# A change to a kernel

A Trainium2 kernel in Tile for eight cores. Each change is traced through the code before it is run; then its result is given, and at the end why.

## The inputs

From the reference program:

~~~python
D_MODEL = 2048
BATCH = 1
SEQ = 256
DEPTH = 1
CHUNK = 64
EPS = 1e-6
M_HEADS = 8
M_QK_DIM = 128
M_V_DIM = D_MODEL // M_HEADS
M_CONV = 4
M_QK = M_HEADS * M_QK_DIM
M_V = M_HEADS * M_V_DIM
A_HEADS = 32
A_KV_HEADS = 4
A_HEAD_DIM = D_MODEL // A_HEADS
A_Q = A_HEADS * A_HEAD_DIM
A_KV = A_KV_HEADS * A_HEAD_DIM
WINDOW = 128
WINDOW_CHUNKS = WINDOW // CHUNK
P_HEADS = 8
P_KEYS = 128
P_EXPERTS = P_KEYS * P_KEYS
P_TOPK = 16
P_QDIM = 256
P_HALF = P_QDIM // 2
P_TOKEN_BLOCK = 128
IN_SPLITS = (M_QK, M_QK, M_V, M_V, M_HEADS, M_HEADS, A_Q, A_KV, A_KV, D_MODEL, D_MODEL)
N_IN = M_QK * 2 + M_V * 2 + M_HEADS * 2 + A_Q + A_KV * 2 + D_MODEL * 2
kernel_name = "hybrid_mlstm_swa_sink_peer_block"
_drawn_inputs = setup_float32
def setup_float32(seed: int = 0) -> dict:
    key = jax.random.key(0)
    ks = jax.random.split(key, 20)
    f32 = jnp.float32
    L = DEPTH
    def nrm(k, shape, scale):
        return jax.random.normal(k, shape, f32) * scale
    return {
        'x': jax.random.normal(ks[0], (BATCH, SEQ, D_MODEL), f32),
        'norm1_w': 1.0 + nrm(ks[1], (L, D_MODEL), 0.02),
        'w_in': nrm(ks[2], (L, D_MODEL, N_IN), D_MODEL ** -0.5),
        'conv_w': nrm(ks[3], (L, M_CONV, 2 * M_QK), M_CONV ** -0.5),
        'b_igate': nrm(ks[4], (L, M_HEADS), 0.1),
        'b_fgate': 3.0 + 3.0 * jax.random.uniform(ks[5], (L, M_HEADS), f32),
        'mlstm_norm_w': 1.0 + nrm(ks[6], (L, M_V_DIM), 0.02),
        'q_norm_w': 1.0 + nrm(ks[7], (L, A_HEAD_DIM), 0.02),
        'k_norm_w': 1.0 + nrm(ks[8], (L, A_HEAD_DIM), 0.02),
        'sinks': nrm(ks[9], (L, A_HEADS), 0.5),
        'w_proj_m': nrm(ks[10], (L, M_V, D_MODEL), M_V ** -0.5),
        'w_proj_a': nrm(ks[11], (L, A_Q, D_MODEL), A_Q ** -0.5),
        'w_out': nrm(ks[12], (L, D_MODEL, D_MODEL), D_MODEL ** -0.5),
        'norm2_w': 1.0 + nrm(ks[13], (L, D_MODEL), 0.02),
        'w_peer_q': nrm(ks[14], (L, D_MODEL, P_HEADS * P_QDIM), D_MODEL ** -0.5),
        'sub_keys': nrm(ks[15], (L, 2, P_KEYS, P_HALF), P_HALF ** -0.5),
        'expert_u': nrm(ks[16], (L, P_EXPERTS, D_MODEL), D_MODEL ** -0.5),
        'expert_v': nrm(ks[17], (L, P_EXPERTS, D_MODEL), P_HEADS ** -0.5),
    }
def setup_float32(seed=0):
    import zlib
    import numpy as np
    out = dict(_drawn_inputs(seed))
    spreads = {}
    factors = {'b_igate': 64.0,
     'mlstm_norm_w': 10.242,
     'q_norm_w': 8.0,
     'k_norm_w': 7.537,
     'sinks': 8.0,
     'norm2_w': 8.895}
    for name, (base, spread) in spreads.items():
        noise = np.random.default_rng([zlib.crc32(name.encode()), seed]).standard_normal(out[name].shape)
        drawn = base * np.exp(spread * noise) if base else spread * noise
        out[name] = __import__('jax').numpy.asarray(drawn.astype(out[name].dtype))
    for name, factor in factors.items():
        out[name] = (out[name] * factor).astype(out[name].dtype)
    return out
def setup_inputs():
    return {k: jnp.asarray(v).astype(jnp.bfloat16) for k, v in setup_float32(0).items()}
~~~

## The kernel

This version passes the check below.

~~~python
from contextlib import ExitStack
from concourse import mybir
import concourse.bass as bass
ACT = mybir.ActivationFunctionType
ALU = mybir.AluOpType
AX = mybir.AxisListType
BF = mybir.dt.bfloat16
HF = mybir.dt.float16
F32 = mybir.dt.float32
U16 = mybir.dt.uint16
GROUPS = [list(range(8))]
EPS = 1e-6
KB = 1024
def input_shard_spec():
    ax = ("core_a", "core_b", "hbm")
    return {
        "expert_u": (None, ax, None),
        "expert_v": (None, ax, None),
        "w_proj_m": (None, None, ax),
        "w_proj_a": (None, None, ax),
        "w_peer_q": (None, None, ax),
        "sinks": (None, ax),
        "b_igate": (None, ax),
        "b_fgate": (None, ax),
    }
def kernel(tc, ins, outs):
    nc = tc.nc
    V, A, PE, PL, SP = nc.vector, nc.scalar, nc.tensor, nc.gpsimd, nc.sync
    out = outs[0]
    es = ExitStack()
    big = es.enter_context(tc.sbuf_pool(name="big", bufs=1))
    cst = es.enter_context(tc.sbuf_pool(name="cst", bufs=1))
    ptr = es.enter_context(tc.psum_pool(name="ptr", bufs=2))
    pmm = es.enter_context(tc.psum_pool(name="pmm", bufs=6))
    def at(shape, dt, kb, name):
        return big.tile(shape, dt, name=name, offset=int(kb * KB))
    cur = {"scr": 35 * KB}
    def scr(shape, dt, name, zone="scr"):
        n = 1
        for d in shape[1:]:
            n *= d
        n *= 4 if dt == F32 else 2
        n = (n + 31) // 32 * 32
        o = cur[zone]
        cur[zone] = o + n
        return big.tile(shape, dt, name=name, offset=o)
    def mm(name="mm", shape=(128, 512), dt=F32):
        return pmm.tile(list(shape), dt, name=name, tag="mm")
    def trt(shape, name="tr", dt=HF):
        return ptr.tile(list(shape), dt, name=name, tag="tr")
    ET = mybir.EngineType
    SYNC = mybir.DependencyInfo(mybir.DependencyClass.Sync, mybir.DependencyReason.DATA)
    def after(inst, dep):
        tc.add_manual_dep(getattr(inst, "ins", inst), getattr(dep, "ins", dep).name, SYNC, reason="load order")
        return inst
    pid = nc.partition_id()
    es.enter_context(tc.manual_schedule(engines={ET.PE, ET.Activation, ET.DVE, ET.SP, ET.Pool}))
    uT = [at([128, 8, 4, 32, 2], BF, 4 * j, f"uT{j}") for j in range(16)]
    us = {}
    wqk = at([128, 16, 256], BF, 64, "wqk")
    wvm = at([128, 16, 256], BF, 72, "wvm")
    wom = at([128, 16, 256], BF, 80, "wom")
    wqa = at([128, 16, 256], BF, 88, "wqa")
    wkv = at([128, 16, 128], BF, 96, "wkv")
    wif = at([128, 16, 16], BF, 100, "wif")
    wg = [at([128, 16, 256], BF, 100.5, "wgm"), at([128, 16, 256], BF, 108.5, "wga")]
    xt = at([128, 2, 2048], BF, 128, "xt")
    xnT = at([128, 16, 256], HF, 136, "xnT")
    hall = [at([128, 8, 512], HF, 144, "hmall"), at([128, 8, 512], HF, 152, "haall")]
    wpj = [at([128, 16, 256], BF, 160, "wpm"), at([128, 16, 256], BF, 168.5, "wpa")]
    xown = cst.tile([128, 2, 256], BF, name="xown")
    xh = xt[:].bitcast(HF)
    ident = cst.tile([128, 128], BF, name="ident")
    idh = cst.tile([128, 128], HF, name="idh")
    identf = cst.tile([128, 128], F32, name="identf")
    onesf = cst.tile([128, 128], F32, name="onesf")
    tri = scr([128, 128], F32, "tri")
    mbig = scr([128, 128], BF, "mbig")
    io2 = cst.tile([128, 128, 2], HF, name="io2")
    io16 = cst.tile([128, 16], HF, name="io16")
    epst = cst.tile([128, 1], F32, name="epst")
    stg = scr([16, 128], BF, "stg")
    stgb = scr([16, 128], BF, "stgb")
    smol = cst.tile([128, 6], BF, name="smol")
    skn = scr([128, 2, 128], BF, "skn")
    zer = scr([128, 128], BF, "zer")
    V.memset(ident[:], 0.0)
    V.memset(zer[:], 0.0)
    V.memset(stgb[:], 0.0)
    V.memset(epst[:], EPS)
    V.memset(onesf[:], 1.0)
    V.memset(mbig[:], 0.0)
    xin = ins["x"][0].rearrange("(b p) d -> p b d", p=128)
    win = ins["w_in"][0].rearrange("(k p) c -> p k c", p=128)
    kp = lambda ap: ap.rearrange("(k p) c -> p k c", p=128)
    uin = ins["expert_u"][0].rearrange("(j p) d -> p j d", p=128)
    vin = ins["expert_v"][0].rearrange("(j p) d -> p j d", p=128)
    def uload(j):
        us[j] = at([128, 8, 512], BF, 117 if j % 2 == 0 else 184.5, f"us{j}")
        src = ins["expert_u"][0][256 * j:256 * j + 256, :].rearrange("(g y) (a d) -> a y g d", y=32, a=4)
        return [SP.dma_start(out=us[j][32 * a:32 * a + 32, :, :], in_=src[a]) for a in range(4)]
    def ut(j):
        for h in range(2):
            V.transpose(out=uT[2 * j + h][:].rearrange("p b g y m -> p g b (y m)").bitcast(F32),
                        in_=us[j][:, 4 * h:4 * h + 4, :].bitcast(F32).rearrange("p g (b x) -> p g b x", x=32))
    SP.dma_start(out=xt[:, 0, :], in_=xin[:, 0, :])
    SP.dma_start(out=xt[:, 1, :], in_=xin[:, 1, :])
    A.preload_act_table_set("natural_log_exp_and_others")
    A.dma_start(out=stg[:], in_=ins["norm1_w"][0].rearrange("(k p) -> k p", p=128))
    A.dma_start(out=stgb[4:12, :], in_=ins["conv_w"][0].rearrange("j (a c) -> j a c", a=2)[:, :, bass.ds(pid * 128, 128)])
    A.dma_start(out=stgb[12:13, 0:64], in_=ins["q_norm_w"][0:1, :])
    A.dma_start(out=stgb[13:14, 0:64], in_=ins["k_norm_w"][0:1, :])
    PL.affine_select(out=ident[:], in_=ident[:], pattern=[[-1, 128]], compare_op=ALU.not_equal, fill=1.0, base=0, channel_multiplier=1)
    PL.dma_start(out=smol[:, 0:1], in_=ins["b_igate"][0].partition_broadcast(128))
    PL.dma_start(out=smol[:, 1:2], in_=ins["b_fgate"][0].partition_broadcast(128))
    PL.dma_start(out=smol[:, 2:6], in_=ins["sinks"][0].partition_broadcast(128))
    n2row = scr([1, 256], BF, "n2row")
    PL.dma_start(out=n2row[:].rearrange("o (a c) -> o a c", a=4), in_=ins["norm2_w"].rearrange("o (a r c) -> o a r c", a=4, r=8)[:, :, bass.ds(pid, 1), :].rearrange("o a r c -> o a (r c)"))
    PL.dma_start(out=stgb[2:4, :], in_=ins["mlstm_norm_w"][0].rearrange("(k p) -> k p", p=128))
    SP.dma_start(out=wif[:], in_=win[:, :, 6144:6160])
    SP.dma_start(out=wqa[:], in_=win[:, :, bass.ds(pid * 256 + 6160, 256)])
    kvh = pid // 2
    SP.dma_start(out=wkv[:, :, 0:64], in_=win[:, :, bass.ds(kvh * 64 + 8208, 64)])
    SP.dma_start(out=wkv[:, :, 64:128], in_=win[:, :, bass.ds(kvh * 64 + 8464, 64)])
    SP.dma_start(out=wqk[:, :, 0:128], in_=win[:, :, bass.ds(pid * 128, 128)])
    SP.dma_start(out=wqk[:, :, 128:256], in_=win[:, :, bass.ds(pid * 128 + 1024, 128)])
    SP.dma_start(out=wvm[:], in_=win[:, :, bass.ds(pid * 256 + 2048, 256)])
    SP.dma_start(out=wom[:], in_=win[:, :, bass.ds(pid * 256 + 4096, 256)])
    SP.dma_start(out=wg[1][:], in_=win[:, :, bass.ds(pid * 256 + 10768, 256)])
    SP.dma_start(out=wg[0][:], in_=win[:, :, bass.ds(pid * 256 + 8720, 256)])
    SP.dma_start(out=skn[:], in_=ins["sub_keys"][0].rearrange("c k h -> k c h"))
    for b in range(2):
        SP.dma_start(out=xown[:, b, :].rearrange("p (a c) -> p a c", a=4), in_=xin[:, b, :].rearrange("p (a r c) -> p a r c", a=4, r=8)[:, :, bass.ds(pid, 1), :].rearrange("p a r c -> p a (r c)"))
    uload(0)
    SP.dma_start(out=wpj[1][:], in_=kp(ins["w_proj_a"][0]))
    SP.dma_start(out=wpj[0][:], in_=kp(ins["w_proj_m"][0]))
    PL.affine_select(out=tri[:], in_=onesf[:], pattern=[[1, 128]], compare_op=ALU.is_ge, fill=0.0, base=0, channel_multiplier=-1)
    PL.affine_select(out=mbig[:], in_=mbig[:], pattern=[[1, 128]], compare_op=ALU.is_ge, fill=1e30, base=0, channel_multiplier=-1)
    PL.iota(io2[:], pattern=[[1, 128], [0, 2]], base=0, channel_multiplier=0, allow_small_or_imprecise_dtypes=True)
    PL.iota(io16[:], pattern=[[1, 16]], base=0, channel_multiplier=0, allow_small_or_imprecise_dtypes=True)
    dmy = cst.tile([128, 8], F32, name="dmy")
    ss = cst.tile([128, 2, 2], F32, name="ss")
    sst = cst.tile([128, 2], F32, name="sst")
    lg = cst.tile([128, 2], F32, name="lg")
    rs1 = cst.tile([128, 2], F32, name="rs1")
    jnk = at([128, 1024], BF, 178.5, "jnk")
    jnk2 = at([128, 1024], BF, 60, "jnk2")
    V.tensor_copy(idh[:], ident[:])
    jnk3 = at([128, 1024], BF, 62, "jnk3")
    for b in range(2):
        A.activation(jnk[:], xt[:, b, 0:1024], ACT.Square, accum_out=ss[:, b, 0:1])
        V.scalar_tensor_tensor(out=(jnk2, jnk3)[b][:], in0=xt[:, b, 1024:2048], scalar=1.0, in1=xt[:, b, 1024:2048], op0=ALU.mult, op1=ALU.mult, accum_out=ss[:, b, 1:2])
        V.tensor_tensor(out=sst[:, b:b + 1], in0=ss[:, b, 0:1], in1=ss[:, b, 1:2], op=ALU.add)
        A.activation(lg[:, b:b + 1], sst[:, b:b + 1], ACT.Ln, scale=1.0 / 2048, bias=epst[:])
        A.activation(rs1[:, b:b + 1], lg[:, b:b + 1], ACT.Exp, scale=-0.5)
    for b in range(2):
        V.tensor_scalar(out=xh[:, b, :], in0=xt[:, b, :], scalar1=rs1[:, b:b + 1], scalar2=None, op0=ALU.mult)
    wu = mm("wu")
    NW = 44
    for i in range(NW):
        PE.matmul(wu[:, 0:128], lhsT=ident[:], rhs=(ident if i == 0 else zer)[:], start=(i == 0), stop=(i == NW - 1))
    vt = trt([128, 16], "vt", BF)
    PE.transpose(vt[:], stg[:], ident[0:16, 0:16])
    vec = cst.tile([128, 32], F32, name="vec")
    V.tensor_copy(vec[:, 0:16], vt[:])
    for q in range(8):
        t = trt([128, 2, 256], "xtr")
        for kk in range(2):
            k = 2 * q + kk
            for b in range(2):
                PE.transpose(t[:, kk, b * 128:b * 128 + 128], xh[:, b, k * 128:k * 128 + 128], idh[:])
        for kk in range(2):
            k = 2 * q + kk
            if q not in (1, 3, 6):
                V.tensor_scalar(out=xnT[:, k, :], in0=t[:, kk, :], scalar1=vec[:, k:k + 1], scalar2=None, op0=ALU.mult)
            else:
                A.mul(xnT[:, k, :], t[:, kk, :], vec[:, k:k + 1])
    V.tensor_copy(identf[:], wu[:, 0:128])
    io1 = cst.tile([128, 16, 2], HF, name="io1")
    V.tensor_copy(io1[:], io2[:, bass.ds(pid * 16, 16), :])
    def nat(o, w, lo=0, n=128):
        for k in range(16):
            PE.matmul(o, lhsT=xnT[:, k, lo:lo + n], rhs=w[:, k, :], start=(k == 0), stop=(k == 15))
    def trn(o, w, c0):
        for k in range(16):
            PE.matmul(o, lhsT=w[:, k, c0:c0 + 128], rhs=xnT[:, k, :], start=(k == 0), stop=(k == 15))
    class Exchange:
        def __init__(self, *dsts):
            self.dsts = dsts
            self.cm = tc.collective(replica_groups=GROUPS, shared_outs=list(dsts), sems=len(dsts))
            self.cc = self.cm.__enter__()
            self.mark = PL.memset(dmy[:], 0.0)
            self.n = 0
        def send(self, src, pat="R p f -> S p R f", a2a=False):
            i = self.n
            self.n += 1
            r = self.cc.sems[i]
            kw = {"rearrange": pat} if a2a else {"repeat": pat}
            inc = self.cc.remote_dma_broadcast_einops(self.dsts[i], src, remote_sem=r, **kw)
            self.cc.wait_inc(r, inc, acquire=[self.dsts[i]])
            if self.n == len(self.dsts):
                self.cm.__exit__(None, None, None)
    gp = mm("gp")
    for b in range(2):
        nat(gp[:, b * 16:b * 16 + 16], wif, b * 128)
    gt = cst.tile([128, 2, 2], F32, name="gt")
    for j in range(2):
        V.tensor_scalar(out=gt[:, j, :], in0=gp[:, 0:32].rearrange("p (b c) -> p b c", b=2)[:, :, bass.ds(pid + 8 * j, 1)].rearrange("p b c -> p (b c)"),
                        scalar1=smol[:, j:j + 1], scalar2=None, op0=ALU.add)
    fab = cst.tile([128, 2], F32, name="fab")
    V.scalar_tensor_tensor(out=fab[:], in0=gt[:, 1, :], scalar=-1.0, in1=gt[:, 1, :], op0=ALU.mult, op1=ALU.max)
    A.activation(fab[:], fab[:], ACT.Exp, scale=-1.0)
    A.activation(fab[:], fab[:], ACT.Ln, bias=1.0)
    lf = cst.tile([128, 2], F32, name="lf")
    V.scalar_tensor_tensor(out=lf[:], in0=gt[:, 1, :], scalar=0.0, in1=fab[:], op0=ALU.min, op1=ALU.subtract)
    qp = mm("qp")
    for b in range(2):
        nat(qp[:, b * 256:b * 256 + 256], wqa, b * 128)
    sq = scr([128, 512], F32, "sq")
    A.activation(sq[:], qp[:], ACT.Square)
    n10 = cst.tile([128, 10], F32, name="n10")
    V.tensor_reduce(out=n10[:, 0:8], in_=sq[:].rearrange("p (a d) -> p a d", d=64), axis=AX.X, op=ALU.add)
    Fp = mm("Fp")
    PE.matmul(Fp[:, 0:1], lhsT=tri[:], rhs=lf[:, 0:1], start=True, stop=True)
    PE.matmul(Fp[:, 1:2], lhsT=onesf[:], rhs=lf[:, 0:1], start=True, stop=False)
    PE.matmul(Fp[:, 1:2], lhsT=tri[:], rhs=lf[:, 1:2], start=False, stop=True)
    Fs = cst.tile([128, 2], F32, name="Fs")
    V.tensor_copy(Fs[:], Fp[:, 0:2])
    av = cst.tile([128, 2], F32, name="av")
    V.tensor_tensor(out=av[:], in0=gt[:, 0, :], in1=Fs[:], op=ALU.subtract)
    kv = mm("kv")
    for b in range(2):
        nat(kv[:, b * 128:b * 128 + 128], wkv, b * 128)
    nat(kv[:, 256:320], wkv[:, :, 64:128], 64)
    ar = mm("ar")
    for b in range(2):
        PE.transpose(ar[0:1, b * 128:b * 128 + 128], av[:, b:b + 1], identf[:])
    vt2 = trt([128, 16], "vt2", BF)
    PE.transpose(vt2[:], stgb[:], ident[0:16, 0:16])
    V.tensor_copy(vec[:, 16:32], vt2[:])
    n2p = trt([128, 2, 2], "n2p", BF)
    for m in range(2):
        PE.transpose(n2p[:, m, 0:1], n2row[:].rearrange("o (q m) -> o m q", m=2)[:, m, :], ident[0:1, 0:1])
    V.tensor_copy(vec[:, 16:18], n2p[:, :, 0])
    kqs = cst.tile([64, 1], F32, name="kqs")
    V.scalar_tensor_tensor(out=kqs[:], in0=vec[0:64, 28:29], scalar=0.125, in1=vec[0:64, 29:30], op0=ALU.mult, op1=ALU.mult)
    mln = cst.tile([128, 2], F32, name="mln")
    V.tensor_scalar(out=mln[:], in0=vec[:, 18:20], scalar1=0.5, scalar2=None, op0=ALU.mult)
    cdg = at([128, 8, 128], BF, 176.5, "cdg")
    for j in range(8):
        V.tensor_scalar(out=cdg[:, j, :], in0=ident[:], scalar1=vec[:, 20 + 2 * (j % 4) + j // 4:21 + 2 * (j % 4) + j // 4], scalar2=None, op0=ALU.mult)
    j4 = scr([128, 64], BF, "j4")
    for b in range(2):
        A.activation(j4[:], kv[:, b * 128:b * 128 + 64], ACT.Square, accum_out=n10[:, 8 + b:9 + b])
    A.activation(n10[:], n10[:], ACT.Ln, scale=1.0 / 64, bias=epst[:])
    A.activation(n10[:], n10[:], ACT.Exp, scale=-0.5)
    arow = scr([1, 256], F32, "arow")
    V.tensor_copy(arow[:], ar[0:1, 0:256])
    mrow = scr([1, 256], F32, "mrow")
    V.tensor_tensor_scan(out=mrow[:], data0=arow[:], data1=arow[:], initial=0.0, op0=ALU.max, op1=ALU.max)
    kn = scr([128, 2, 64], HF, "kn")
    for b in range(2):
        V.tensor_scalar(out=kn[:, b, :], in0=kv[:, b * 128:b * 128 + 64], scalar1=n10[:, 8 + b:9 + b], scalar2=None, op0=ALU.mult)
    qn = scr([128, 8, 64], HF, "qn")
    V.tensor_tensor(out=qn[:], in0=qp[:].rearrange("p (a d) -> p a d", d=64), in1=n10[:, 0:8].unsqueeze(2).to_broadcast([128, 8, 64]), op=ALU.mult)
    vd = scr([128, 3, 2, 64], HF, "vd")
    for j, c0 in ((0, 64), (1, 256), (2, 192)):
        A.copy(vd[:, j, :, :], kv[:, c0:c0 + 64].unsqueeze(1).to_broadcast([128, 2, 64]))
    qk = mm("qk")
    trn(qk[:, 0:256], wqk, 0)
    Mb = mm("Mb")
    PE.matmul(Mb[:, 0:128], lhsT=onesf[0:1, :], rhs=mrow[:, 0:128], start=True, stop=False)
    PE.matmul(Mb[:, 0:128], lhsT=ident[:], rhs=mbig[:], start=False, stop=True)
    PE.matmul(Mb[:, 128:256], lhsT=onesf[0:1, :], rhs=mrow[:, 128:256], start=True, stop=True)
    PE.matmul(Mb[:, 256:384], lhsT=onesf[0:1, :], rhs=mrow[:, 128:256], start=True, stop=False)
    PE.matmul(Mb[:, 256:384], lhsT=ident[:], rhs=mbig[:], start=False, stop=True)
    for b in range(2):
        PE.matmul(Mb[:, 384 + b:385 + b], lhsT=mrow[:, b * 128:b * 128 + 128], rhs=onesf[0:1, 0:1], start=True, stop=True)
    kt = trt([64, 256], "kt")
    for b in range(2):
        PE.transpose(kt[:, b * 128:b * 128 + 128], kn[:, b, :], idh[:])
    kTa = scr([64, 256], HF, "kTa")
    V.tensor_scalar(out=kTa[:], in0=kt[:], scalar1=kqs[:], scalar2=None, op0=ALU.mult)
    qt = trt([64, 4, 256], "qt")
    for h in range(4):
        for b in range(2):
            PE.transpose(qt[:, h, b * 128:b * 128 + 128], qn[:, b * 4 + h, :], idh[:])
    qTa = scr([64, 4, 256], HF, "qTa")
    V.tensor_copy(qTa[:], qt[:])
    flo = cst.tile([128, 2], F32, name="flo")
    V.scalar_tensor_tensor(out=flo[:], in0=Mb[:, 384:386], scalar=-1.0, in1=Fs[:], op0=ALU.mult, op1=ALU.subtract)
    V.tensor_scalar(out=flo[:], in0=flo[:], scalar1=20.0, scalar2=None, op0=ALU.min)
    A.activation(flo[:], flo[:], ACT.Exp)
    DT = scr([128, 384], F32, "DT")
    A.activation(DT[:, 0:256], Mb[:, 0:256], ACT.Exp, scale=-1.0, bias=av[:, 0:1])
    A.activation(DT[:, 256:384], Mb[:, 256:384], ACT.Exp, scale=-1.0, bias=av[:, 1:2])
    trn(qk[:, 256:512], wqk, 128)
    cin = scr([128, 2, 259], HF, "cin")
    V.memset(cin[:, :, 0:3], 0.0)
    V.tensor_copy(cin[:, :, 3:259], qk[:].rearrange("p (a t) -> p a t", a=2))
    pes = []
    for b in range(2):
        Lp = mm("Lp")
        L = Lp[:].rearrange("p (h s) -> p h s", h=4)
        for h in range(4):
            if b == 0:
                PE.matmul(L[:, h, :], lhsT=qTa[:, h, 0:128], rhs=kTa[:, 0:128], start=True, stop=True)
            else:
                PE.matmul(L[0:64, h, :], lhsT=qTa[:, h, 128:192], rhs=kTa[:, 64:192], start=True, stop=True)
                PE.matmul(L[64:128, h, :], lhsT=qTa[:, h, 192:256], rhs=kTa[:, 128:256], start=True, stop=True)
        if b == 0:
            V.memset(L[0:64, :, 64:128], -1e30)
        mx = scr([128, 4], F32, f"mx{b}")
        V.tensor_reduce(out=mx[:], in_=L, axis=AX.X, op=ALU.max)
        V.tensor_tensor(out=mx[:], in0=mx[:], in1=smol[:, 2:6], op=ALU.max)
        se = scr([128, 4], F32, f"se{b}")
        V.tensor_tensor(out=se[:], in0=smol[:, 2:6], in1=mx[:], op=ALU.subtract)
        V.tensor_scalar(out=mx[:], in0=mx[:], scalar1=-1.0, scalar2=None, op0=ALU.mult)
        pe = scr([128, 4, 128], HF, f"pe{b}")
        zz = scr([128, 4], F32, f"zz{b}")
        for h in range(4):
            A.activation(pe[:, h, :], L[:, h, :], ACT.Exp, bias=mx[:, h:h + 1], accum_out=zz[:, h:h + 1])
        A.activation(se[:], se[:], ACT.Exp)
        pes.append((pe, zz, se))
    vau = scr([128, 2, 257], HF, "vau")
    V.memset(vau[:, :, 256:257], 1.0)
    vp = mm("vp")
    nat(vp[:, 0:256], wvm, 0)
    cv = mm("cv")
    for a in range(2):
        for j in range(4):
            PE.matmul(cv[:, a * 256:a * 256 + 256], lhsT=cdg[:, 4 * a + j, :], rhs=cin[:, a, j:j + 256], start=(j == 0), stop=(j == 3))
    th = scr([128, 512], F32, "th")
    A.activation(th[:], cv[:], ACT.Tanh, scale=0.5)
    for b in range(2):
        pe, zz, se = pes[b]
        V.tensor_tensor(out=zz[:], in0=zz[:], in1=se[:], op=ALU.add)
        V.reciprocal(zz[:], zz[:])
        for h in range(4):
            V.tensor_scalar(out=pe[:, h, :], in0=pe[:, h, :], scalar1=zz[:, h:h + 1], scalar2=None, op0=ALU.mult)
    qkT = scr([128, 512], HF, "qkT")
    V.scalar_tensor_tensor(out=qkT[:], in0=th[:], scalar=1.0, in1=cv[:], op0=ALU.add, op1=ALU.mult)
    nat(vp[:, 256:512], wvm, 128)
    hT = [scr([128, 512], HF, "hmT"), scr([128, 512], HF, "haT")]
    pTs = []
    for b in range(2):
        pe = pes[b][0]
        pt = trt([128, 4, 128], "pt")
        for h in range(4):
            PE.transpose(pt[:, h, :], pe[:, h, :], idh[:])
        pT = scr([128, 4, 128], HF, f"pT{b}")
        V.tensor_copy(pT[:], pt[:])
        pTs.append(pT)
    A.copy(vau[:, :, 0:256], vp[:].rearrange("p (b c) -> p b c", b=2))
    op_ = mm("op")
    nat(op_[:, 0:256], wom, 0)
    for b in range(2):
        pT = pTs[b]
        Op = mm("Op")
        O = Op[:].rearrange("p (h t) -> p h t", h=4)
        if b == 0:
            PE.matmul(Op[:], lhsT=vd[:, 0, :, :], rhs=pT[:], start=True, stop=True)
        else:
            PE.matmul(O[:, :, 0:64], lhsT=vd[:, 1, :, :], rhs=pT[:, :, 0:64], start=True, stop=True)
            PE.matmul(O[:, :, 64:128], lhsT=vd[:, 2, :, :], rhs=pT[:, :, 64:128], start=True, stop=True)
        for e in range(2):
            eng = V.tensor_copy if e else A.copy
            eng(hT[1][e * 64:e * 64 + 64, :].rearrange("p (j t) -> p j t", j=2)[:, :, b * 128:b * 128 + 128],
                Op[e * 64:e * 64 + 64, :].rearrange("p (j e t) -> p j e t", j=2, e=2)[:, :, e, :])
    x_ha = Exchange(hall[1][:])
    x_ha.send(hT[1][:])
    x_hm = Exchange(hall[0][:])
    Sp = mm("Sp")
    PE.matmul(Sp[:, 0:256], lhsT=qkT[:, 256:384], rhs=qkT[:, 0:256], start=True, stop=True)
    PE.matmul(Sp[:, 256:384], lhsT=qkT[:, 384:512], rhs=qkT[:, 128:256], start=True, stop=True)
    PT = scr([128, 384], HF, "PT")
    V.scalar_tensor_tensor(out=PT[:], in0=Sp[:, 0:384], scalar=0.25 * 128 ** -0.5, in1=DT[:], op0=ALU.mult, op1=ALU.mult)
    nat(op_[:, 256:512], wom, 128)
    so = scr([128, 512], F32, "so")
    A.activation(so[:], op_[:], ACT.Tanh, scale=0.5)
    V.tensor_scalar(out=so[:], in0=so[:], scalar1=1.0, scalar2=None, op0=ALU.add)
    hn = scr([128, 512], HF, "hn")
    st4 = cst.tile([128, 2, 4], F32, name="st4")
    nps = []
    for b in range(2):
        np_ = mm("np_")
        nps.append(np_)
        PE.matmul(np_[:, 0:257], lhsT=PT[:, b * 128:b * 128 + 128], rhs=vau[:, 0, :], start=True, stop=(b == 0))
        if b == 1:
            PE.matmul(np_[:, 0:257], lhsT=PT[:, 256:384], rhs=vau[:, 1, :], start=False, stop=True)
        j3 = scr([128, 256], BF, f"j3{b}")
        A.activation(j3[:], np_[:, 0:256], ACT.Square, scale=1.0 / 16, accum_out=st4[:, b, 0:1])
        V.tensor_copy(st4[:, b, 1:2], np_[:, 256:257])
    V.scalar_tensor_tensor(out=st4[:, :, 1:2], in0=st4[:, :, 1:2], scalar=-1.0, in1=st4[:, :, 1:2], op0=ALU.mult, op1=ALU.max)
    V.tensor_tensor(out=st4[:, :, 1:2], in0=st4[:, :, 1:2], in1=flo[:].unsqueeze(2), op=ALU.max)
    V.scalar_tensor_tensor(out=st4[:, :, 2:3], in0=st4[:, :, 1:2], scalar=EPS, in1=st4[:, :, 1:2], op0=ALU.mult, op1=ALU.mult)
    V.scalar_tensor_tensor(out=st4[:, :, 2:3], in0=st4[:, :, 2:3], scalar=1e-18, in1=st4[:, :, 0:1], op0=ALU.max, op1=ALU.add)
    A.preload_act_table_set("natural_log_exp_and_others")
    A.activation(st4[:, :, 3:4], st4[:, :, 2:3], ACT.Ln)
    A.activation(st4[:, :, 3:4], st4[:, :, 3:4], ACT.Exp, scale=-0.5)
    for b in range(2):
        V.scalar_tensor_tensor(out=hn[:, b * 256:b * 256 + 256], in0=nps[b][:, 0:256], scalar=st4[:, b, 3:4], in1=so[:, b * 256:b * 256 + 256], op0=ALU.mult, op1=ALU.mult)
    sg = [None, None]
    def gate(z, mid=None):
        gg = mm("gg")
        trn(gg[:, 0:256], wg[z], 0)
        if mid:
            mid()
        trn(gg[:, 256:512], wg[z], 128)
        s = at([128, 512], F32, 176.5 + 2 * z, f"sg{z}")
        A.activation(s[:], gg[:], ACT.Tanh, scale=0.5)
        V.tensor_scalar(out=s[:], in0=s[:], scalar1=1.0, scalar2=0.5, op0=ALU.add, op1=ALU.mult)
        sg[z] = s
    def mid():
        ht = trt([128, 2, 256], "ht")
        for j in range(2):
            for b in range(2):
                PE.transpose(ht[:, j, b * 128:b * 128 + 128], hn[:, b * 256 + j * 128:b * 256 + j * 128 + 128], idh[:])
        for j in range(2):
            V.tensor_scalar(out=hT[0][:, j * 256:j * 256 + 256], in0=ht[:, j, :], scalar1=mln[:, j:j + 1], scalar2=None, op0=ALU.mult)
    gate(1)
    mid()
    x_hm.send(hT[0][:])
    yall = [at([128, 8, 256], HF, 128 + 4 * m, f"yall{m}") for m in range(2)]
    x_y = Exchange(yall[0][:], yall[1][:])
    gate(0)
    skT = cst.tile([128, 2, 128], F32, name="skT")
    st_ = trt([128, 2, 128], "st_", BF)
    for c in range(2):
        PE.transpose(st_[:, c, :], skn[:, c, :], ident[:])
    V.tensor_copy(skT[:], st_[:])
    wo = at([128, 16, 256], BF, 64, "wo")
    wpq = at([128, 16, 256], BF, 72, "wpq")
    def woload(a):
        return SP.dma_start(out=wo[:, :, 64 * a:64 * a + 64], in_=kp(ins["w_out"][0])[:, :, bass.ds(pid * 64 + 512 * a, 64)])
    def wpqload(a):
        src = ins["w_peer_q"][0].rearrange("(a r x m) c -> a x r (m c)", a=4, r=8, m=2)
        return SP.dma_start(out=wpq[32 * a:32 * a + 32, :, :].rearrange("x (r m) c -> x r (m c)", m=2), in_=src[a])
    after(woload(0), x_hm.mark)
    woload(1)
    after(woload(2), x_y.mark)
    woload(3)
    for a in range(4):
        wpqload(a)
    ut(0)
    yT = [cst.tile([128, 256], HF, name=f"yT{m}") for m in range(2)]
    yb = [at([128, 512], F32, 180.5, "yb0"), at([128, 512], F32, 182.5, "yb1")]
    for z in (1, 0):
        for m in range(2):
            zp = mm("zp", (128, 256))
            c = slice(m * 256, m * 256 + 256)
            for k in range(16):
                PE.matmul(zp[:], lhsT=wpj[z][:, k, m * 128:m * 128 + 128],
                          rhs=hall[z][:, k // 2, (k % 2) * 256:(k % 2) * 256 + 256], start=(k == 0), stop=(k == 15))
            V.tensor_tensor(out=yb[z][:, c], in0=zp[:], in1=sg[z][:, c], op=ALU.mult)
            if z == 0:
                V.tensor_tensor(out=yT[m][:], in0=yb[0][:, c], in1=yb[1][:, c], op=ALU.add)
                x_y.send(yT[m][:])
    xall = [at([128, 8, 256], BF, 160 + 4 * m, f"xall{m}") for m in range(2)]
    ssr = cst.tile([128, 8, 2], F32, name="ssr")
    x_x = Exchange(xall[0][:], xall[1][:], ssr[:])
    vt_ = [None] * 16
    for j in range(4, 16):
        vt_[j] = at([128, 2048], BF, 64 + 4 * j, f"v{j}")
    VORD = list(range(4, 16)) + list(range(4))
    def vload(j):
        return SP.dma_start(out=vt_[j][:], in_=vin[:, j, :])
    msg = [cst.tile([128, 256], BF, name=f"msg{m}") for m in range(2)]
    sso = cst.tile([128, 2], F32, name="sso")
    x2s = at([128, 512], F32, 168.5, "x2s")
    x2b = at([128, 512], BF, 172.5, "x2b")
    xps = [mm("xp", (128, 256)) for m in range(2)]
    for j in range(2):
        for m in range(2):
            xp = xps[m]
            if j == 0:
                for b in range(2):
                    PE.matmul(xp[:, b * 128:b * 128 + 128], lhsT=xown[:, b, :].rearrange("p (q m) -> p m q", m=2)[:, m, :], rhs=ident[:], start=(b == 0), stop=False)
            for r in range(8):
                PE.matmul(xp[:], lhsT=wo[:, 2 * r + j, :].rearrange("p (q m) -> p m q", m=2)[:, m, :], rhs=yall[j][:, r, :], start=False, stop=(j == 1 and r == 7))
    sp2 = mm("sp2")
    for m in range(2):
        c = slice(m * 256, m * 256 + 256)
        V.tensor_scalar(out=msg[m][:], in0=xps[m][:], scalar1=vec[:, 16 + m:17 + m], scalar2=None, op0=ALU.mult)
        A.activation(x2s[:, c], xps[m][:], ACT.Square)
        x_x.send(msg[m][:])
    for b in range(2):
        for m in range(2):
            PE.matmul(sp2[:, b:b + 1], lhsT=x2s[:, m * 256 + b * 128:m * 256 + b * 128 + 128], rhs=onesf[:, 0:1], start=(m == 0), stop=(m == 1))
    V.tensor_copy(sso[:], sp2[:, 0:2])
    x_x.send(sso[:])
    iall = [cst.tile([128, 8, 48], HF, name=f"iall{b}") for b in range(2)]
    x_i = [Exchange(iall[0][:])]
    hist = [x_i[0].mark] * 3
    def metered(f, j):
        d = f(j)
        d = d if isinstance(d, list) else [d]
        after(d[0], hist[-3])
        hist.append(d[-1])
    for j in range(1, 8):
        metered(uload, j)
    for m in range(2):
        A.copy(x2b[:, m * 256:m * 256 + 256], xps[m][:])
    x2r = cst.tile([128, 2, 256], BF, name="x2r")
    xrt = trt([128, 2, 256], "xrt", BF)
    for m in range(2):
        for b in range(2):
            PE.transpose(xrt[:, b, m * 128:m * 128 + 128], x2b[:, m * 256 + b * 128:m * 256 + b * 128 + 128], ident[:])
    A.copy(x2r[:].rearrange("p b (q m) -> p b m q", m=2), xrt[:].rearrange("p b (m q) -> p b m q", m=2))
    A.preload_act_table_set("natural_log_exp_and_others")
    ssx = cst.tile([128, 2], F32, name="ssx")
    V.tensor_reduce(out=ssx[:], in_=ssr[:].rearrange("p r b -> p b r"), axis=AX.X, op=ALU.add)
    rs2 = cst.tile([128, 2], F32, name="rs2")
    A.activation(rs2[:], ssx[:], ACT.Ln, scale=1.0 / 2048, bias=epst[:])
    A.activation(rs2[:], rs2[:], ACT.Exp, scale=-0.5)
    dgs = []
    for b in range(2):
        dg = at([128, 128], F32, 173.5 + 0.5 * b, f"dg{b}")
        V.tensor_scalar(out=dg[:], in0=identf[:], scalar1=rs2[:, b:b + 1], scalar2=None, op0=ALU.mult)
        dgs.append(dg)
    qqs = [mm("qq", (128, 256)) for m in range(2)]
    for j in range(2):
        for m in range(2):
            for r in range(8):
                PE.matmul(qqs[m][:], lhsT=wpq[:, 2 * r + j, m * 128:m * 128 + 128], rhs=xall[j][:, r, :], start=(j == 0 and r == 0), stop=(j == 1 and r == 7))
    qf = at([128, 512], F32, 170.5, "qf")
    for m in range(2):
        A.copy(qf[:, m * 256:m * 256 + 256], qqs[m][:])
    rp = mm("rp")
    for b in range(2):
        PE.matmul(rp[:, b * 128:b * 128 + 128], lhsT=onesf[:], rhs=dgs[b][:], start=True, stop=True)
    rb = cst.tile([128, 256], BF, name="rb")
    V.tensor_copy(rb[:], rp[:, 0:256])
    ut(1)
    xs = at([128, 16, 256], HF, 136, "xs")
    for j in range(2):
        for q in range(2):
            V.tensor_tensor(out=xs[:].rearrange("p (r j) t -> p j r t", j=2)[:, j, 4 * q:4 * q + 4, :], in0=xall[j][:, 4 * q:4 * q + 4, :],
                            in1=rb[:].unsqueeze(1).to_broadcast([128, 4, 256]), op=ALU.mult)
    sc = mm("sc")
    for b in range(2):
        for c in range(2):
            PE.matmul(sc[:, b * 256 + c * 128:b * 256 + c * 128 + 128], lhsT=qf[:, c * 256 + b * 128:c * 256 + b * 128 + 128], rhs=skT[:, c, :], start=True, stop=True)
    for j in range(4):
        vt_[j] = at([128, 2048], BF, 64 + 4 * j, f"v{j}")
    rcv = {(0, 0): cst.tile([128, 8, 64], BF, name="rcv00")}
    x_r = []
    for j in VORD:
        metered(vload, j)
    v16 = cst.tile([128, 2, 2, 16], F32, name="v16")
    i16 = cst.tile([128, 2, 2, 16], U16, name="i16")
    l16 = cst.tile([128, 2, 2, 16], HF, name="l16")
    bst = cst.tile([128, 2, 16], F32, name="bst")
    pos = cst.tile([128, 2, 16], U16, name="pos")
    pab = cst.tile([128, 2, 2, 16], U16, name="pab")
    pabf = cst.tile([128, 2, 2, 16], HF, name="pabf")
    msg2 = [cst.tile([128, 3, 16], HF, name=f"msg2{b}") for b in range(2)]
    def topk(b):
        s = [sc[:, b * 256 + c * 128:b * 256 + c * 128 + 128] for c in range(2)]
        s2 = [at([128, 128], F32, 128 + 0.5 * (2 * b + c), f"s2_{b}{c}") for c in range(2)]
        for c in range(2):
            V.max(v16[:, b, c, 0:8], s[c])
        for c in range(2):
            V.match_replace(s2[c][:], v16[:, b, c, 0:8], s[c], -1e30)
        for c in range(2):
            V.max(v16[:, b, c, 8:16], s2[c][:])
        cd = at([128, 16, 16], F32, 130 + b, f"cd{b}")
        V.tensor_tensor(out=cd[:], in0=v16[:, b, 0, :].unsqueeze(2).to_broadcast([128, 16, 16]), in1=v16[:, b, 1, :].unsqueeze(1).to_broadcast([128, 16, 16]), op=ALU.add)
        cdf = cd[:].rearrange("p a b -> p (a b)")
        V.max_index(i16[:, b, 0, 0:8], v16[:, b, 0, 0:8], s[0])
        V.max(bst[:, b, 0:8], cdf)
        V.max_index(i16[:, b, 1, 0:8], v16[:, b, 1, 0:8], s[1])
        cd2 = at([128, 256], F32, 132 + b, f"cd2_{b}")
        V.match_replace(cd2[:], bst[:, b, 0:8], cdf, -1e30)
        V.max_index(i16[:, b, 0, 8:16], v16[:, b, 0, 8:16], s2[0][:])
        V.max(bst[:, b, 8:16], cd2[:])
        V.max_index(i16[:, b, 1, 8:16], v16[:, b, 1, 8:16], s2[1][:])
        V.max_index(pos[:, b, 0:8], bst[:, b, 0:8], cdf)
        V.max_index(pos[:, b, 8:16], bst[:, b, 8:16], cd2[:])
        V.tensor_copy(l16[:, b, :, :], i16[:, b, :, :])
        nm = cst.tile([128, 1], F32, name=f"nm{b}")
        V.scalar_tensor_tensor(out=nm[:], in0=bst[:, b, 0:1], scalar=-1.0, in1=rs2[:, b:b + 1], op0=ALU.mult, op1=ALU.mult)
        ge = cst.tile([128, 16], F32, name=f"ge{b}")
        gz = cst.tile([128, 1], F32, name=f"gz{b}")
        A.activation(ge[:], bst[:, b, :], ACT.Exp, scale=rs2[:, b:b + 1], bias=nm[:], accum_out=gz[:])
        A.preload_act_table_set("gelu_and_others")
        V.tensor_scalar(out=pab[:, b, 0, :], in0=pos[:, b, :], scalar1=4, scalar2=None, op0=ALU.logical_shift_right)
        V.tensor_scalar(out=pab[:, b, 1, :], in0=pos[:, b, :], scalar1=15, scalar2=None, op0=ALU.bitwise_and)
        V.tensor_copy(pabf[:, b, :, :], pab[:, b, :, :])
        eq = at([128, 2, 16, 16], HF, 134 + b, f"eq{b}")
        V.tensor_tensor(out=eq[:], in0=pabf[:, b, :, :].unsqueeze(3).to_broadcast([128, 2, 16, 16]),
                        in1=io16[:].unsqueeze(1).unsqueeze(1).to_broadcast([128, 2, 16, 16]), op=ALU.is_equal)
        V.tensor_tensor(out=eq[:], in0=eq[:], in1=l16[:, b, :, :].unsqueeze(2).to_broadcast([128, 2, 16, 16]), op=ALU.mult)
        with nc.allow_low_precision("integers below 128 are exact in float16"):
            V.tensor_reduce(out=msg2[b][:, 0:2, :], in_=eq[:], axis=AX.X, op=ALU.add)
        V.reciprocal(gz[:], gz[:])
        V.tensor_scalar(out=msg2[b][:, 2, :], in0=ge[:], scalar1=gz[:], scalar2=None, op0=ALU.mult)
        x_i[b].send(msg2[b][:].rearrange("p q k -> p (q k)"))
        if b == 0:
            x_i.append(Exchange(iall[1][:]))
        else:
            x_r.append(Exchange(rcv[0, 0][:]))
    GA = at([128, 16, 256], HF, 144, "GA")
    P = [at([128, 16, 128], HF, 152 + 4 * b, f"P{b}") for b in range(2)]
    Gs = [at([128, 16, 128], HF, 160 + 4 * b, f"Gs{b}") for b in range(2)]
    O1 = [at([128, 64, 16, 2], HF, 128 + 4 * b, f"O1_{b}") for b in range(2)]
    idx = [cst.tile([128, 3, 128], HF, name=f"idx{b}") for b in range(2)]
    pend = {}
    def upair(jp):
        up = mm("up")
        for jj in range(2):
            for k in range(16):
                PE.matmul(up[:, jj * 256:jj * 256 + 256], lhsT=uT[2 * jp + jj][:, k // 2, :, :, k % 2].rearrange("p g y -> p (g y)"), rhs=xs[:, k, :], start=(k == 0), stop=(k == 15))
        ups[jp] = up
    ups = {}
    def gelu(jp):
        up = ups[jp]
        A.activation(GA[:, 2 * jp:2 * jp + 2, :].rearrange("p a t -> p (a t)"), up[:], ACT.Gelu)
    def route(b):
        ir = cst.tile([128, 3, 8, 16], HF, name=f"ir{b}")
        A.copy(ir[:], iall[b][:].rearrange("p r (g k) -> p g r k", k=16))
        it = trt([128, 3, 128], "it")
        for q in range(3):
            PE.transpose(it[:, q, :], ir[:, q, :, :].rearrange("p r k -> p (r k)"), idh[:])
        A.copy(idx[b][:], it[:])
    def oneh1(b):
        V.tensor_tensor(out=O1[b][:], in0=idx[b][:, 0, :].rearrange("p (a b) -> p a b", b=2).unsqueeze(2).to_broadcast([128, 64, 16, 2]),
                        in1=io1[:].unsqueeze(1).to_broadcast([128, 64, 16, 2]), op=ALU.is_equal)
        V.tensor_tensor(out=O1[b][:], in0=O1[b][:], in1=idx[b][:, 2, :].rearrange("p (a b) -> p a b", b=2).unsqueeze(2).to_broadcast([128, 64, 16, 2]), op=ALU.mult)
    def onehot(g):
        b, t0 = g // 4, (g % 4) * 32
        O2 = at([128, 16, 128, 2], HF, 168.5 + 8 * (g % 3), f"O2_{g}")
        V.tensor_tensor(out=O2[:], in0=idx[b][:, 1, t0:t0 + 32].rearrange("p (a b) -> p a b", b=2).unsqueeze(2).to_broadcast([128, 16, 128, 2]),
                        in1=io2[:].unsqueeze(1).to_broadcast([128, 16, 128, 2]), op=ALU.is_equal)
        pend[g] = O2
    def gmat(g):
        b, t0 = g // 4, (g % 4) * 32
        Gp = mm("Gp")
        for t in range(32):
            PE.matmul(Gp[:, t * 16:t * 16 + 16], lhsT=pend[g][:, t // 2, :, t % 2], rhs=O1[b][:, (t0 + t) // 2, :, t % 2], start=True, stop=True)
        A.copy(Gs[b][:, :, t0:t0 + 32], Gp[:].rearrange("p (t i) -> p i t", i=16))
    def pmul(b, c):
        V.tensor_tensor(out=P[b][:, 4 * c:4 * c + 4, :], in0=Gs[b][:, 4 * c:4 * c + 4, :], in1=GA[:, 4 * c:4 * c + 4, b * 128:b * 128 + 128], op=ALU.mult)
    topk(0)
    for j in range(4):
        if j >= 2:
            ut(j)
        upair(j)
        gelu(j)
    route(0)
    ut(4)
    upair(4)
    ut(5)
    topk(1)
    gelu(4)
    for j in range(5, 8):
        if j > 5:
            ut(j)
        upair(j)
        gelu(j)
    oneh1(0)
    for g in range(4):
        onehot(g)
        gmat(g)
    route(1)
    for c in range(4):
        pmul(0, c)
    oneh1(1)
    for g in range(4, 8):
        onehot(g)
    fin = at([128, 2, 256], BF, 189.5, "fin")
    fall = at([128, 8, 256], BF, 136, "fall")
    oap = out[0].rearrange("(b p) (a r c) -> b a p r c", p=128, a=4, r=8)
    def vchunk(b, i, more=None):
        op2 = mm("op2")
        for n, e in enumerate(VORD):
            PE.matmul(op2[:], lhsT=P[b][:, e, :], rhs=vt_[e][:, i * 512:i * 512 + 512], start=(n == 0), stop=(n == 15))
        vout(b, i, op2, more)
    def vout(b, i, op2, more=None):
        ev = at([128, 8, 64], BF, 184.5 + (b * 4 + i) % 4, f"ev{b}{i}")
        A.copy(ev[:], op2[:].rearrange("p (s c) -> p s c", s=8))
        if (b, i) != (0, 0):
            rcv[b, i] = at([128, 8, 64], BF, 160 + 4 * b + i, f"rcv{b}{i}")
            x_r.append(Exchange(rcv[b, i][:], *([more[:]] if more else [])))
        x_r[-1].send(ev[:], "R p S f -> S p R f", True)
    def vall(b):
        ops = [mm("op2") for i in range(4)]
        for n, e in enumerate(VORD):
            for i in range(4):
                PE.matmul(ops[i][:], lhsT=P[b][:, e, :], rhs=vt_[e][:, i * 512:i * 512 + 512], start=(n == 0), stop=(n == 15))
            if n in (7, 9, 11, 13):
                gmat(4 + (n - 7) // 2)
        for i in range(4):
            vout(b, i, ops[i])
    def vsum(b, i):
        rc = rcv[b, i][:]
        fs = at([128, 64], F32, 188.5 + 0.25 * ((b * 4 + i) % 2), f"fs{b}{i}")
        V.tensor_reduce(out=fs[:], in_=rc.rearrange("p r c -> p c r"), axis=AX.X, op=ALU.add)
        V.tensor_tensor(out=fin[:, b, i * 64:i * 64 + 64], in0=fs[:], in1=x2r[:, b, i * 64:i * 64 + 64], op=ALU.add)
    def emit(b, c0, c1):
        f = at([128, 8, c1 - c0], BF, 140 + 4 * (c0 > 0), f"f{b}{c0}") if b else fall
        Exchange(f[:]).send(fin[:, b, c0:c1])
        for a in range(c0 // 64, c1 // 64):
            SP.dma_start(out=oap[b, a], in_=f[:, :, a * 64 - c0:a * 64 - c0 + 64])
    vall(0)
    for c in range(4):
        pmul(1, c)
    vchunk(1, 0)
    for i in range(4):
        vsum(0, i)
    emit(0, 0, 256)
    vchunk(1, 1)
    vsum(1, 0)
    vchunk(1, 2)
    vsum(1, 1)
    vsum(1, 2)
    emit(1, 0, 192)
    f3 = at([128, 8, 64], BF, 144, "f3")
    vchunk(1, 3, f3)
    vsum(1, 3)
    x_r[-1].send(fin[:, 1, 192:256])
    SP.dma_start(out=oap[1, 3], in_=f3[:])
    es.close()
~~~

## The check

Each version is built for the chip and then run in the instruction-level simulator with its race detector on. The run must end, and the outputs must be finite and agree with the reference within bounds. A version can fail by a data race, a semaphore race, a deadlock, NaN or inf, wrong values, a read of memory that it has not written, or a refusal by the build. The simulator fills memory that was never written with NaN and refuses most reads of bytes that still belong to an earlier tile. Tile gives a tile its slot at its first write; tiles of one tag take their slots in the order in which the code first writes them, while other ready work may be reordered; a deadlock over slots is found when the kernel is built.

## Change 1, to the kernel above

~~~diff
--- before.py
+++ after.py
@@ -460,10 +460,8 @@
     ssr = cst.tile([128, 8, 2], F32, name="ssr")
     x_x = Exchange(xall[0][:], xall[1][:], ssr[:])
     vt_ = [None] * 16
-    for j in range(4, 16):
+    def vload(j):
         vt_[j] = at([128, 2048], BF, 64 + 4 * j, f"v{j}")
-    VORD = list(range(4, 16)) + list(range(4))
-    def vload(j):
         return SP.dma_start(out=vt_[j][:], in_=vin[:, j, :])
     msg = [cst.tile([128, 256], BF, name=f"msg{m}") for m in range(2)]
     sso = cst.tile([128, 2], F32, name="sso")
@@ -497,7 +495,7 @@
         d = d if isinstance(d, list) else [d]
         after(d[0], hist[-3])
         hist.append(d[-1])
-    for j in range(1, 8):
+    for j in (1, 2):
         metered(uload, j)
     for m in range(2):
         A.copy(x2b[:, m * 256:m * 256 + 256], xps[m][:])
@@ -519,19 +517,19 @@
         V.tensor_scalar(out=dg[:], in0=identf[:], scalar1=rs2[:, b:b + 1], scalar2=None, op0=ALU.mult)
         dgs.append(dg)
     qqs = [mm("qq", (128, 256)) for m in range(2)]
+    rp = mm("rp")
+    rb = cst.tile([128, 256], BF, name="rb")
     for j in range(2):
         for m in range(2):
+            if (j, m) == (0, 1):
+                for b in range(2):
+                    PE.matmul(rp[:, b * 128:b * 128 + 128], lhsT=onesf[:], rhs=dgs[b][:], start=True, stop=True)
+                V.tensor_copy(rb[:], rp[:, 0:256])
             for r in range(8):
                 PE.matmul(qqs[m][:], lhsT=wpq[:, 2 * r + j, m * 128:m * 128 + 128], rhs=xall[j][:, r, :], start=(j == 0 and r == 0), stop=(j == 1 and r == 7))
     qf = at([128, 512], F32, 170.5, "qf")
     for m in range(2):
         A.copy(qf[:, m * 256:m * 256 + 256], qqs[m][:])
-    rp = mm("rp")
-    for b in range(2):
-        PE.matmul(rp[:, b * 128:b * 128 + 128], lhsT=onesf[:], rhs=dgs[b][:], start=True, stop=True)
-    rb = cst.tile([128, 256], BF, name="rb")
-    V.tensor_copy(rb[:], rp[:, 0:256])
-    ut(1)
     xs = at([128, 16, 256], HF, 136, "xs")
     for j in range(2):
         for q in range(2):
@@ -541,12 +539,10 @@
     for b in range(2):
         for c in range(2):
             PE.matmul(sc[:, b * 256 + c * 128:b * 256 + c * 128 + 128], lhsT=qf[:, c * 256 + b * 128:c * 256 + b * 128 + 128], rhs=skT[:, c, :], start=True, stop=True)
-    for j in range(4):
-        vt_[j] = at([128, 2048], BF, 64 + 4 * j, f"v{j}")
+    sc1 = at([128, 256], F32, 125, "sc1")
+    A.copy(sc1[:], sc[:, 256:512])
     rcv = {(0, 0): cst.tile([128, 8, 64], BF, name="rcv00")}
     x_r = []
-    for j in VORD:
-        metered(vload, j)
     v16 = cst.tile([128, 2, 2, 16], F32, name="v16")
     i16 = cst.tile([128, 2, 2, 16], U16, name="i16")
     l16 = cst.tile([128, 2, 2, 16], HF, name="l16")
@@ -556,7 +552,7 @@
     pabf = cst.tile([128, 2, 2, 16], HF, name="pabf")
     msg2 = [cst.tile([128, 3, 16], HF, name=f"msg2{b}") for b in range(2)]
     def topk(b):
-        s = [sc[:, b * 256 + c * 128:b * 256 + c * 128 + 128] for c in range(2)]
+        s = [(sc1 if b else sc)[:, c * 128:c * 128 + 128] for c in range(2)]
         s2 = [at([128, 128], F32, 128 + 0.5 * (2 * b + c), f"s2_{b}{c}") for c in range(2)]
         for c in range(2):
             V.max(v16[:, b, c, 0:8], s[c])
@@ -641,39 +637,49 @@
         A.copy(Gs[b][:, :, t0:t0 + 32], Gp[:].rearrange("p (t i) -> p i t", i=16))
     def pmul(b, c):
         V.tensor_tensor(out=P[b][:, 4 * c:4 * c + 4, :], in0=Gs[b][:, 4 * c:4 * c + 4, :], in1=GA[:, 4 * c:4 * c + 4, b * 128:b * 128 + 128], op=ALU.mult)
+    ut(1)
+    metered(uload, 3)
+    ut(2)
+    metered(uload, 4)
+    for j in range(4):
+        metered(vload, j)
+    upair(0)
+    upair(1)
     topk(0)
-    for j in range(4):
-        if j >= 2:
-            ut(j)
-        upair(j)
-        gelu(j)
+    gelu(0)
+    gelu(1)
+    upair(2)
+    gelu(2)
+    ut(3)
+    metered(uload, 5)
+    ut(4)
+    metered(uload, 6)
+    for j in range(4, 12):
+        metered(vload, j)
     route(0)
-    ut(4)
+    upair(3)
+    gelu(3)
     upair(4)
+    gelu(4)
+    oneh1(0)
+    onehot(0)
     ut(5)
-    topk(1)
-    gelu(4)
-    for j in range(5, 8):
-        if j > 5:
-            ut(j)
-        upair(j)
-        gelu(j)
-    oneh1(0)
-    for g in range(4):
+    gmat(0)
+    upair(5)
+    gelu(5)
+    for g in range(1, 4):
         onehot(g)
         gmat(g)
-    route(1)
-    for c in range(4):
+    metered(uload, 7)
+    metered(vload, 12)
+    for c in range(3):
         pmul(0, c)
-    oneh1(1)
-    for g in range(4, 8):
-        onehot(g)
     fin = at([128, 2, 256], BF, 189.5, "fin")
     fall = at([128, 8, 256], BF, 136, "fall")
     oap = out[0].rearrange("(b p) (a r c) -> b a p r c", p=128, a=4, r=8)
     def vchunk(b, i, more=None):
         op2 = mm("op2")
-        for n, e in enumerate(VORD):
+        for n, e in enumerate(range(16)):
             PE.matmul(op2[:], lhsT=P[b][:, e, :], rhs=vt_[e][:, i * 512:i * 512 + 512], start=(n == 0), stop=(n == 15))
         vout(b, i, op2, more)
     def vout(b, i, op2, more=None):
@@ -683,15 +689,10 @@
             rcv[b, i] = at([128, 8, 64], BF, 160 + 4 * b + i, f"rcv{b}{i}")
             x_r.append(Exchange(rcv[b, i][:], *([more[:]] if more else [])))
         x_r[-1].send(ev[:], "R p S f -> S p R f", True)
-    def vall(b):
-        ops = [mm("op2") for i in range(4)]
-        for n, e in enumerate(VORD):
-            for i in range(4):
-                PE.matmul(ops[i][:], lhsT=P[b][:, e, :], rhs=vt_[e][:, i * 512:i * 512 + 512], start=(n == 0), stop=(n == 15))
-            if n in (7, 9, 11, 13):
-                gmat(4 + (n - 7) // 2)
+    ops = []
+    def vpart(e):
         for i in range(4):
-            vout(b, i, ops[i])
+            PE.matmul(ops[i][:], lhsT=P[0][:, e, :], rhs=vt_[e][:, i * 512:i * 512 + 512], start=(e == 0), stop=(e == 15))
     def vsum(b, i):
         rc = rcv[b, i][:]
         fs = at([128, 64], F32, 188.5 + 0.25 * ((b * 4 + i) % 2), f"fs{b}{i}")
@@ -702,7 +703,33 @@
         Exchange(f[:]).send(fin[:, b, c0:c1])
         for a in range(c0 // 64, c1 // 64):
             SP.dma_start(out=oap[b, a], in_=f[:, :, a * 64 - c0:a * 64 - c0 + 64])
-    vall(0)
+    ops += [mm("op2") for i in range(4)]
+    for e in range(12):
+        vpart(e)
+    topk(1)
+    ut(6)
+    for j in range(13, 16):
+        metered(vload, j)
+    ut(7)
+    upair(6)
+    gelu(6)
+    route(1)
+    upair(7)
+    gelu(7)
+    oneh1(1)
+    onehot(4)
+    gmat(4)
+    pmul(0, 3)
+    onehot(5)
+    gmat(5)
+    for e in range(12, 16):
+        vpart(e)
+    for i in range(4):
+        vout(0, i, ops[i])
+    onehot(6)
+    gmat(6)
+    onehot(7)
+    gmat(7)
     for c in range(4):
         pmul(1, c)
     vchunk(1, 0)
~~~

### Trace

1. The diff, hunk by hunk.
- Hunk 1: `vt_[j]` is created inside `vload`; `VORD` goes.
- Hunk 2: only `uload` 1 and 2 are issued early.
- Hunk 3: `rp`/`rb` move between `qqs[0]` and `qqs[1]` (tag "mm"); `ut(1)` leaves this place.
- Hunk 4: new `sc1` at 125 KiB, copied by ScalarE from `sc[:, 256:512]`; the bulk `vload` loop goes.
- Hunk 5: `topk(1)` reads `sc1`.
- Hunk 6: the main order is rewritten: `ut`, `uload`, `vload`, `upair`, `gelu`, `route`, one-hots. `vchunk` uses `range(16)`.
- Hunk 7: `vall` becomes `ops` plus `vpart(e)`.
- Hunk 8: `topk(1)`, pairs 6 and 7, `route(1)` and groups 4 to 7 follow `vpart(0..11)`.

2. Names. `VORD` was used by the vload loop, `vchunk` and `vall`; all three are changed or gone. `vt_[0..3]` are loaded before `topk(0)`, `vt_[4..11]` before `route(0)`, `vt_[12]` before `pmul(0,0)`, `vt_[13..15]` after `ut(6)`. `vpart(0..11)` and later `vpart(12..15)` each come after their loads. `ops` is defined before `vpart` and filled before its first call. Every `uload(j)` precedes `ut(j)`: 1 and 2 early, 3 and 4 before `topk(0)`, 5 and 6 around `ut(4)`, 7 before `ut(7)`.

3. `rp` between the `qq` groups. `qqs[0]` takes j=0 matmuls with its group left open, then `rp` is written, then `qqs[1]`. Could the `start=True` of `rp` clear bits of the open group? Each "mm" tile is padded to its own bank, and the Trainium skill (PSUM) limits the clear to the 2 KiB bank written. First writes go qq0, rp, qq1, three of six slots. `rp` needs `dgs`, written by VectorE from `rs2`; neither needs `qqs`. VectorE's `rb` copy stands before `xs`, its reader. Closed.

4. `sc1`. Size 256 × 4 = 1024 bytes, 125 to 126 KiB. `us` even tiles hold 8 × 512 × 2 = 8192 bytes from 117, ending exactly at 125. `v15` spans 124 to 128 and does overlap. It is loaded after `ut(6)`, and `ut(6)` follows `topk(1)`, the last reader of `sc1`; the load depends on release of `sc1` and `us6`. The writer is `A.copy(sc1[:], sc[:, 256:512])`, fp32 PSUM to SBUF, legal for ScalarE. All four matmuls into `sc` precede it. ScalarE and VectorE then both read the `sc` bank: would that be a bank collision? The framework orders any same-bank pair of two engines within one tensor, so the copy and `V.max(…, s[0])` are serialised.

5. The "mm" slots. The order after `sc` is up0, up1, up2, up3, up4, Gp0, up5, Gp1 to Gp3, ops×4, up6, up7, Gp4, Gp5, Gp6, Gp7, op2.
- First trip: `sc`, up0 and up1 live together; `gelu(0)` waits behind `topk(0)`'s Exp on ScalarE, which needs only VectorE. VectorE there needs `sc`, already written. Three slots are held, and up2 makes four.
- Middle: four `ops` are open from `vpart(0)` to `vout`. up6 and up7 take the remaining two. Does Gp4 then starve? `gelu(6)` frees up6 before Gp4, and it needs only up6 and the earlier ScalarE work. Gp5 takes the slot of up7 or Gp4, both drained by ScalarE. Slots come from a free pool, so holding `ops` does not block a ring order.
- Last: the `vout(0,i)` copies are issued before Gp6. No cycle.

6. Open accumulation over `ops`. `start=(e == 0)`, `stop=(e == 15)`; the intervening up6, `it` of `route(1)`, up7, Gp4 and Gp5 are in other banks, so no bit of an open group is cleared. The sum covers e = 0..15 once.

7. Data before use. `pmul(0,c)` reads `GA[:, 4c:4c+4]`: c=0 needs gelu 0,1; c=1 needs 2,3; c=2 needs 4,5, all issued before it. c=3 needs 6,7, issued before `pmul(0, 3)`. All four t-blocks of `Gs[0]` come from `gmat(0..3)`, before c=0. `vpart(0..11)` reads P chunks 0 to 2; `vpart(12..15)` reads chunk 3. `pmul(1,c)` follows `gmat(7)`. Closed.

8. O1 against the top-k scratch. `oneh1(0)` now precedes `topk(1)`: `O1_0` is 128 to 132, while `s2_10` is 129, `s2_11` 129.5, `cd1` 131. Does `topk(1)` overwrite a live one-hot? The last reader of `O1_0` is `gmat(3)`, earlier in program order, so the first write of `s2_10` waits for its release. `gmat(3)` on TensorE is ahead of the `vpart`s, and its operands `O2_3` and `O1_0` come from earlier VectorE work, so no cycle. `cd2_1` (133) and `eq1` (135) precede `oneh1(1)`, which writes `O1_1` at 132 to 136.

9. The 184.5 region. `us1`, `us3`, `us5`, `us7`, `O2_2` and `O2_5` all occupy 184.5 to 192.5. Program order: us1, `ut(1)`, us3, `ut(3)`, us5, `ut(5)`, `onehot(2)`, `gmat(2)`, us7, `ut(7)`, `onehot(5)`, `gmat(5)`, then `ev` and `fin`. Each owner's last reader stands before the next owner's first write. `uload(7)` is printed after `gmat(3)`, so us7 cannot precede `O2_2`. `O2_6` (168.5) and `O2_7` (176.5) reuse `O2_3` and `O2_4`, both read before. Closed.

10. The SP queue. Order: u1, u2, u3, u4, v0-3, u5, u6, v4-11, u7, v12, v13-15. u3 waits for `ut(1)`, u4 for `ut(2)`; both need only u1 and u2. v0-3 (64 to 80) wait for `wo` and `wpq`, last read by `xp` and `qq`. u5 waits for `ut(3)` behind `topk(0)`. u6 waits for `ut(4)`, fed by u4. u7 waits for `gmat(2)`, which needs `ut(5)` and hence u5, plus `route(0)`. v13 (116 to 120) waits for `ut(6)`, fed by u6. `hist[-3]` always names an earlier load: for u4 it is u1, for v0 u2. No load waits on a later one.

11. Exchanges. Order stays iall0, iall1, rcv00, rcv01 and so on, each opened after the previous closes. `topk(0)` opens iall1, `topk(1)` closes it and opens rcv00, closed by `vout(0,0)`. `rcv01..03` (161 to 164) overlap `Gs[0]`, last read by `pmul(0,3)`, before any `vout`. The wait for iall1 in `route(1)` blocks ScalarE after `gelu(6)`, but every core's send comes from `topk(1)`, which depends on no peer's `route(1)`. No cross-core cycle.

12. ScalarE tables. `topk(1)` runs Exp after `gelu(5)` and before `gelu(6)`; it ends with the Gelu preload. A function outside the active set would give wrong data, but the Trainium skill (ScalarE) says the compiler back end puts a load before each activation that needs one. `A.copy` is in every set.

13. Weighing. No fault was found in order, space, slots or operands. The riskiest new access is the write of `s2_10` over `O1_0`, closed by `gmat(3)` standing before `topk(1)`; next is the four held `ops` with two free slots, closed by `gelu(6)` standing before `gmat(4)`. The forecast is a pass, with the residual risk in slot handling under the fixed order.

Verdict before the run: it passes the check (chance of passing: 88 in 100).

### Result

The version passed the check.

## Why change 1 passed

A near version deadlocked:

~~~text
concourse.bass_interp.DeadlockException: Deadlock detected!
Tile O2_1_1481 (needed by I-1482, InstTensorTensor from kernel.py::629) is waiting for a slot of tag 'offset=180736 bytes=8192 bufs=1 align_bytes=32' of pool 'big' (bufs=1); live tiles on the bytes of that tag's free slots: sc1_1116.
If tiles on the same bytes must be live at the same time, give one of them other bytes, for example with offset= or a larger ring window.
Core 0, ins I-1484, InstMatmult from kernel.py::636 deadlocked waiting for instruction I-1482, InstTensorTensor from kernel.py::629 to complete in instruction I-1484
[cut]
~~~

From that version to this one:

~~~diff
--- before.py
+++ after.py
@@ -540,5 +540,5 @@
         for c in range(2):
             PE.matmul(sc[:, b * 256 + c * 128:b * 256 + c * 128 + 128], lhsT=qf[:, c * 256 + b * 128:c * 256 + b * 128 + 128], rhs=skT[:, c, :], start=True, stop=True)
-    sc1 = at([128, 256], F32, 176.5, "sc1")
+    sc1 = at([128, 256], F32, 125, "sc1")
     A.copy(sc1[:], sc[:, 256:512])
     rcv = {(0, 0): cst.tile([128, 8, 64], BF, name="rcv00")}
~~~

The copy `A.copy(sc1[:], sc[:, 256:512])` keeps `sc1` live until `topk(1)`, its only reader, which is issued after `vpart(0..11)`. So a tile first written on its bytes in between waits for `topk(1)`, and `topk(1)` must not in turn wait for that write.

In the near version `sc1` stood at 176.5 KiB, byte 180736. `onehot(1)` creates `O2_1` at `168.5 + 8 * (g % 3)`, also 176.5, with 8192 bytes. It is issued before `topk(1)` on VectorE, under `tc.manual_schedule`. `O2_1` needed the bytes of `sc1`, and `sc1` is released only by VectorE work behind that very instruction. The message names this: I-1482 waits for a slot of the tag at offset 180736, held by live tile `sc1_1116`, and the matmul I-1484 (`gmat`) waits for I-1482. This is a stop on slots, not a race.

At 125 the 1024 bytes are 128000 to 129024. `us` tiles of even index end at 128000. The only later tile on the bytes is `v15`, 126976 to 131072, and its load comes from `for j in range(13, 16): metered(vload, j)`, printed after `topk(1)`. The rule, from code and message: a tile's last reader must not be queued behind the first writer of a tile that is written after it on the same bytes.

On a chip. No chip run of this version is shown, and a pass in the simulator leaves that open.

The trace in hindsight. The forecast was right. Step 4 decided it: it placed `sc1` at 125 to 126 KiB, found `us` of even index ending at 125 and `v15` overlapping, and put that load after `topk(1)`.

Step 10 is false in one phrase, "`hist[-3]` always names an earlier load": `hist` starts as three times `x_i[0].mark`, a memset, so u1, u2 and u3 are tied to that mark. Its examples, u4 to u1 and v0 to u2, recount correctly.

Step 13 ranked `s2_10` over `O1_0` and the held `ops` above `sc1`, the one access that a near version broke. Its doubt about slot handling is settled by the pass.

To carry over. When a change adds a tile at a fixed offset and its reader is moved later, list every tile first written on those bytes between its write and its last read in issue order; under `tc.manual_schedule`, one such writer on the reader's own queue stops the build.
